# A change to a kernel

A Trainium2 kernel in raw Bass. Each change is traced through the code before it is run; then its result is given, and at the end why.

## The inputs

From the reference program:

~~~python
D_MODEL = 2048
BATCH = 1
SEQ = 256
DEPTH = 2
GRID_W = 64
CTX_LEN = 256
HD = 64
H_A = 8
D_A = H_A * HD
H_B = 12
HKV_B = 4
D_B = H_B * HD
KV_B = HKV_B * HD
H_C = 6
NOPE_C = 128
ROPE_DIM = 64
QK_C = NOPE_C + ROPE_DIM
V_C = 128
D_C = H_C * V_C
Q_LORA = 768
KV_LORA = 512
D_MIX = D_A + D_B + D_C
N_IN = 3 * D_A + D_B + 2 * KV_B + Q_LORA + KV_LORA + ROPE_DIM + D_MIX
NA_ROWS = 8
NA_COLS = 16
SW_WINDOW = 128
SW_BLOCK = 128
Q_BLOCK = 128
ROPE_BASE = 10000.0
ADA_SCALE = 0.5
EPS = 1e-6
NEG_INF = -1e30
DEPTH_2 = 1
N_META = 16
POOL_WIDTH = D_MODEL
POOL_WINDOWS = (2, 4, 8, 16)
N_POOL_GROUPS = len(POOL_WINDOWS)
POOL_GROUP = POOL_WIDTH // N_POOL_GROUPS
CONV_WIDTH = D_MODEL
CONV_K = 3
N_BRANCHES = 2
FFN_HIDDEN = ((8 * D_MODEL // 3 + 255) // 256) * 256
IN_PROJ_WIDTH = POOL_WIDTH + 3 * CONV_WIDTH + N_BRANCHES * D_MODEL
_drawn_inputs = setup_inputs
def setup_inputs(seed=0):
    out = dict(first_inputs(seed))
    for name, value in second_inputs(seed + 1).items():
        if name != "x":
            out[name + "_2"] = value
    return out
def setup_inputs(seed=0):
    import zlib
    import numpy as np
    out = dict(_drawn_inputs(seed))
    spreads = {}
    factors = {'norm_w': 8.0,
     'b_ada': 8.0,
     'qn_a': 8.0,
     'kn_a': 8.0,
     'rpb_a': 8.0,
     'qn_b': 8.0,
     'kn_b': 8.0,
     'sink_b': 8.0,
     'qa_norm': 8.0,
     'kva_norm': 8.0,
     'w_qb': 3.327,
     'qn_c': 8.0,
     'kn_c': 8.0,
     'norm_mix_g_2': 2.993,
     'b_gate_2': 8.0,
     'pool_scale_2': 47.021,
     'norm_ffn_g_2': 20.173,
     'norm_final_g_2': 7.772}
    for name, (base, spread) in spreads.items():
        noise = np.random.default_rng([zlib.crc32(name.encode()), seed]).standard_normal(out[name].shape)
        drawn = base * np.exp(spread * noise) if base else spread * noise
        out[name] = __import__('jax').numpy.asarray(drawn.astype(out[name].dtype))
    for name, factor in factors.items():
        out[name] = (out[name] * factor).astype(out[name].dtype)
    return out
~~~

## The kernel

This version passes the check below. Parts that the changes do not touch are left out, as marked.

~~~python
import concourse.bass as bass
import numpy as np
from concourse import mybir
F32 = mybir.dt.float32
F32R = mybir.dt.float32r
ALU = mybir.AluOpType
ACT = mybir.ActivationFunctionType
AXX = mybir.AxisListType.X
P = 128
D = 2048
DT = D // P
L = 256
LC = 256
DEPTH = 2
HD = 64
H_A, H_B, HKV_B, H_C = 8, 12, 4, 6
NOPE, ROPE, V_C = 128, 64, 128
QK_C = NOPE + ROPE
Q_LORA, KV_LORA = 768, 512
GRID_W, NA_COLS, NA_ROWS = 64, 16, 8
SW = 128
META = 16
N2 = META + L
FFN = 5632
FT = FFN // P
WINDOWS = (2, 4, 8, 16)
EPS = 1e-6
NEG = -1e30
CH = 1024
RING = 4
T_QA, T_QB, T_CQ, T_KA, T_VA, T_KB, T_VB, T_CKV, T_KPE = 0, 4, 10, 16, 20, 24, 26, 28, 32
NT = 33
T_QN, T_QR, T_KR, T_KN, T_VC = 0, 6, 10, 16, 22
T_COPY_C = (13, 14, 15, 28, 29, 30)
B_ORDER = [h for g in (0, 6) for a in range(g, g + 3) for h in (a, a + 3)]
def table(fields):
    at, out = 0, {}
    for name, n in fields:
        out[name] = (at, at + n)
        at += n
    return out, at
CONST, NCONST = table([
    ("ident", P), ("rev", P), ("rot", P), ("cos", L), ("sin", L), ("band", 2 * P), ("cols", L),
    ("pair", 66), ("cq", 34), ("ckv", 34), ("nope", 23), ("rope", 22), ("kpe", 12), ("mean", 1), ("sum4", 2), ("eps", 1)])
PARAM, NPARAM = table([
    ("b_ada", 2 * 48), ("norm_w", 2 * DT), ("qn_a", 2), ("kn_a", 2), ("qn_b", 2), ("kn_b", 2),
    ("qa_norm", 2 * 6), ("kva_norm", 2 * 4), ("qn_n", 2), ("qn_r", 2), ("kn_n", 2), ("kn_r", 2),
    ("sink", 2 * H_B), ("cond", 2 * DT), ("norm_mix", DT), ("b_gate", 2 * DT),
    ("pool_scale", DT), ("conv_w", 3 * DT), ("norm_ffn", DT), ("norm_final", DT)])
class Mark:
    __slots__ = ("of", "v")
    def __init__(self, of, v):
        self.of, self.v = of, v
class Count:
    def __init__(self, prog, handle=None, step=1):
        self.prog, self.handle, self.step, self.v = prog, handle, step, 0
        prog.counts.append(self)
    def inc(self, ins):
        ins.then_inc(self.handle, self.step)
        self.v += self.step
        m = Mark(self, self.v)
        self.prog.marks.append(m)
        return m
class Prog:
    def __init__(self, nc):
        self.nc, self.counts, self.marks = nc, [], []
        self.turn = None
        self.start, self.stride = {}, {}
        self.body = 0
        self.nsem = 0
    def sem(self, name, step=1):
        self.nsem += 1
        return Count(self, self.nc.alloc_semaphore(name), step)
    def value(self, of, v):
        if self.turn is None or v <= self.start[of] or not self.stride[of]:
            return v
        return v + (self.turn - 2) * self.stride[of]
    def wait(self, eng, *marks):
        best = {}
        for m in marks:
            if m is None:
                continue
            if isinstance(m, (list, tuple)):
                for x in m:
                    if x is not None and (x.of not in best or best[x.of] < x.v):
                        best[x.of] = x.v
            elif m.of not in best or best[m.of] < m.v:
                best[m.of] = m.v
        for of, v in best.items():
            eng.wait_ge(of.handle, self.value(of, v))
# ... lines 91 to 99 left out
        after = {c: c.v for c in self.counts}
# ... lines 101 to 113 left out
def host_chunks():
    out = []
    def stage(name, layer, kt, groups, mt):
        kpc = CH // (mt * P)
        for cols in groups:
            for k0 in range(0, kt, kpc):
                out.append((name, layer, k0, min(kpc, kt - k0), cols))
    def span(a, n):
        return [[(a + i, a + i + 512)] for i in range(0, n, 512)]
# ... lines 123 to 126 left out
    cq, ckv, kpe, z = 2816, 3584, 4096, 4160
# ... lines 128 to 130 left out
    def grouped(cols):
        flat = [c for a, b in cols for c in range(a, b, HD)]
        return [[(c, c + HD) for c in flat[i:i + 8]] for i in range(0, len(flat), 8)]
# ... lines 134 to 162 left out
def build(nc, stream, xT, metaT, const_d, param_d, sel_d, rpb_d, z_d, x_d, out_d, dbg=None):
    pr = Prog(nc)
    wait, value = pr.wait, pr.value
    SP, AC, VE, PO, PE = nc.sync, nc.scalar, nc.vector, nc.gpsimd, nc.tensor
    act_n, dve_n, pool_n, pe_n = (pr.sem(n) for n in ("act_n", "dve_n", "pool_n", "pe_n"))
    raw_n = [pr.sem(f"raw_n{i}", 16) for i in range(RING)]
    load_n = [pr.sem(f"load_n{i}", 16) for i in range(10)]
    store_n = [pr.sem(f"store_n{i}", 16) for i in range(4)]
    chunk = Count(pr)
    def act(ins):
        return act_n.inc(ins)
    def dve(ins):
        return dve_n.inc(ins)
    def pool(ins):
        return pool_n.inc(ins)
    def pe(ins):
        return pe_n.inc(ins)
    base = (nc.sbuf_base + 63) // 64 * 64
    place = [base]
    def region(nbytes):
        at = place[0]
        place[0] += (nbytes + 31) // 32 * 32
        return at
    def sb(name, shape, dt, at):
        n = 4 * int(np.prod(shape[1:]))
        assert at + n <= nc.sbuf_usable_end, (name, at + n)
        return nc.alloc_sbuf_tensor_at("sb_" + name, list(shape), dt, offset=at)
    def own(name, shape, dt=F32):
        return sb(name, shape, dt, region(4 * int(np.prod(shape[1:]))))
    const = own("const", [P, NCONST])
    param = own("param", [P, NPARAM])
# ... lines 194 to 198 left out
    nsink = own("nsink", [P, H_B])
    stat = own("stat", [P, 4, 4])
    raw = own("raw", [P, RING, CH])
    whi = own("whi", [P, RING, CH], F32R)
    wlo = own("wlo", [P, RING, CH], F32R)
    block = region(153600)
    HB = 16 * 512 * 4
    HH = sb("hi", [P, DT, 512], F32R, block)
    HL = sb("lo", [P, DT, 512], F32R, block + HB)
    T = sb("T", [P, NT, 512], F32, block + 2 * HB)
    tmp_at = block + 2 * HB + NT * 2048
    TMP = sb("tmp", [P, 10, 512], F32, tmp_at)
    arow = sb("arow", [4, 512], F32, tmp_at)
    sel = sb("sel", [32, 16, P], F32, tmp_at)
    bias = [sb(f"bias{t}", [P, H_A, L], F32, block + t * HB + 10 * 2048) for t in range(2)]
    ka_copy = sb("ka_copy", [P, 512], F32, block + 15 * 2048)
    NB = DT * N2 * 4
    PH = sb("pooled_hi", [P, DT, N2], F32R, block)
    PL = sb("pooled_lo", [P, DT, N2], F32R, block + NB)
    CHI = sb("conv_hi", [P, DT, N2], F32R, block + 2 * NB)
    CLO = sb("conv_lo", [P, DT, N2], F32R, block + 3 * NB)
    YA = sb("ya", [P, DT, N2], F32, block + 4 * NB)
    G4 = sb("g4", [P, 4, N2], F32, block + 5 * NB)
    FH = sb("ffn_hi", [P, FT, N2], F32R, block)
    FL = sb("ffn_lo", [P, FT, N2], F32R, block + FT * N2 * 4)
    hn_at = block + 2 * FT * N2 * 4
    NH = sb("hn_hi", [P, DT, N2], F32R, hn_at)
    NL = sb("hn_lo", [P, DT, N2], F32R, hn_at + NB)
    t3_at = hn_at + 2 * NB
    res_at = block + 153600 - NB
    assert t3_at + 4 * N2 * 4 <= res_at and block + 5 * NB + 4 * (N2 + 2) * 4 <= hn_at
    RES = sb("res", [P, DT, N2], F32, res_at)
    T2 = sb("tmp2", [P, 8, N2 + 16], F32, block + 3 * NB)
    T3 = sb("tmp3", [P, 4, N2], F32, t3_at)
    T4 = sb("tmp4", [P, 4, N2], F32, hn_at)
    CV = sb("cv", [P, 4, N2 + 2], F32, block + 5 * NB)
    PS = nc.alloc_psum_tensor("ps", [P, 8, 512], F32)
    def C(name, rows=P):
        a, b = CONST[name]
        return const[0:rows, a:b]
    def Pm(name, i, n=1):
        a = PARAM[name][0] + i
        return param[:, a:a + n]
    ident = C("ident")
    def load(q, eng, out, in_):
        return load_n[q].inc(eng.dma_start(out, in_))
    def store(q, eng, out, in_):
        return store_n[q].inc(eng.dma_start(out, in_))
    table_in = [load(0, PO, const[:, :], const_d), load(0, PO, param[:, :], param_d)][-1]
    raw_free = [None] * RING
    hl_free = [None] * RING
    st = {"pos": 0, "set": 0}
    def next_weights(width):
        s = st["pos"] % RING
        st["pos"] += 1
        wait(SP, raw_free[s])
        landed = raw_n[s].inc(SP.dma_start(raw[:, s, 0:width], stream[value(chunk, chunk.v)][:, 0:width]))
        chunk.v += 1
# ... lines 257 to 265 left out
    def flush(turn_shift=0):
        while pend:
            fn, g, bank0, done = pend.pop(0)
            set_free[bank0 // 4] = fn(g, bank0, done)
    def next_set():
        st["set"] ^= 1
        return 4 * (st["set"] ^ 1)
    def gemm(groups, kt, mt, n, hi, lo, evac, ready=None):
        kpc = CH // (mt * P)
        nch = -(-kt // kpc)
# ... lines 276 to 297 left out
        def turn(i):
            if pr.body:
                pend[:] = [(evac, 2 * (i - 1) + 1, pend[0][2], pend[0][3])]
            for u in range(2):
                one(2 * i + u, u, pr.body == 0 and isinstance(i, int) and i == 0 and u == 0)
# ... lines 303 to 320 left out
        for j, (name, scale) in enumerate((("qn_a", HD ** -0.5), ("qn_b", HD ** -0.5),
                                           ("qn_n", QK_C ** -0.5), ("qn_r", QK_C ** -0.5))):
# ... lines 323 to 327 left out
    def ada_evac(g, bank0, done):
        wait(AC, done, ada_last.get("turned"))
        row = act(AC.activation(arow[:, :], PS[0:4, bank0, :], ACT.Copy))
        wait(PE, row, ada_last.get("added"))
# ... lines 332 to 334 left out
        ada_last["turned"] = turned = pe(mm)
        wait(VE, turned)
        for s in range(2):
            added = dve(VE.tensor_tensor(ada_g[:, g, :, s], PS[:, bank0 + 1, s:8:2], b_ada_g[:, g, :], ALU.add))
# ... lines 339 to 361 left out
    def slot(name, n):
        r = ring.setdefault(name, [0, [None] * n])
        i = r[0] % n
        r[0] += 1
        return i, r
    def root(src, dst, marks, n, mean_scale=1.0):
        wait(AC, *marks)
        rows = dst.shape[0]
        r = act(AC.activation(dst, src, ACT.Sqrt, bias=C("eps", rows), scale=mean_scale))
        wait(VE, r)
        return dve(VE.reciprocal(dst, dst)), r
    def layer(l, x_tiles, x_ready):
        last = l == DEPTH - 1
        nq = L if last else L + LC
        streams = 1 if last else 2
# ... lines 377 to 421 left out
        def z_evac(g, bank0, done):
            wait(AC, done)
            for m in range(4):
                i = m % 2
                wait(AC, zr["free"][i])
                a = act(AC.activation(TMP[:, 6 + i, 0:nq], PS[:, bank0 + m, 0:nq], ACT.Silu))
                wait(PO, a)
                zr["free"][i] = store(i, PO, z_d[4 * g + m][:, 0:nq], TMP[:, 6 + i, 0:nq])
            return [a]
        def to_T(t0, n):
            def evac(g, bank0, done):
                wait(AC, done, x_kept)
                wait(VE, done, x_kept)
                for m in range(4):
                    dst = T[:, t0 + 4 * g + m, 0:n]
                    if m % 2:
                        a = act(AC.activation(dst, PS[:, bank0 + m, 0:n], ACT.Copy))
                    else:
                        v = dve(VE.tensor_copy(dst, PS[:, bank0 + m, 0:n]))
                return [a, v]
            return evac
# ... lines 443 to 446 left out
        def kpe_evac(g, bank0, done):
            wait(AC, done)
            return [act(AC.activation(T[:, T_KPE, :], PS[:, bank0, :], ACT.Copy))]
        gemm(1, DT, 1, 512, HH, HL, kpe_evac)
        z_stored = list(zr["free"])
        flush()
        proj = [set_free[0], set_free[1]]
        everything = lambda: [Mark(x, x.v) for x in (act_n, dve_n, pe_n, pool_n)]
# ... lines 455 to 463 left out
        sel_in = load(1, PO, sel[:, :, :], sel_d)
        wait(AC, all_done, z_stored)
        wait(PE, all_done)
        wait(VE, all_done)
        def fan_in(jobs, rows, lhs, nb):
            free = [None] * 3
            for n, (tile, kind, t, cols) in enumerate(jobs):
                i = n % 3
                wait(AC, free[i])
                a = act(AC.activation(TMP[:, 5 + i, 0:cols], T[:, tile, 0:cols], ACT.Square))
                wait(PE, a)
                free[i] = pe(PE.matmul(PS[0:rows, nb, 0:cols], lhs(kind, t), TMP[:, 5 + i, 0:cols],
                                       start=(n == 0), stop=(n == len(jobs) - 1)))
            return free[i]
        def lhs1(kind, t):
            a = CONST[kind][0]
            if kind == "pair":
                return const[:, a + 32 - 2 * t:a + 32 - 2 * t + 34]
            return const[:, a:a + 34]
        done = fan_in(jobs, 34, lhs1, 7)
        rr, _ = root(PS[0:34, 7, :], TMP[0:34, 4, :], [done], 512)
        weights = {T_QA: (wq8[:, 4 * l:4 * l + 1], 4), T_KA: (Pm("kn_a", l), 4),
                   T_QB: (wq8[:, 4 * l + 1:4 * l + 2], 6), T_KB: (Pm("kn_b", l), 2)}
        def spread(n, tile, lhs, rhs, wgt, cols, free, rows=slice(0, P), src=None):
            b = n % 4
            wait(PE, free[b])
            m = pe(PE.matmul(PS[:, b, 0:cols], lhs, rhs[:, 0:cols], start=True, stop=True))
            wait(VE, m)
            src = T[rows, tile, 0:cols] if src is None else src
            free[b] = dve(VE.scalar_tensor_tensor(T[rows, tile, 0:cols], src, wgt, PS[rows, b, 0:cols],
                                                  ALU.mult, ALU.mult))
            return free[b]
# ... lines 496 to 498 left out
        for n, (tile, kind, t, cols) in enumerate(jobs):
# ... lines 500 to 502 left out
            else:
# ... lines 504 to 507 left out
                normed[tile] = spread(n, tile, const[0:34, r:r + 1].to_broadcast([34, P]), TMP[0:34, 4, :],
                                      w_ap, cols, free)
        def rope(tiles, marks, tmp=(6, 7)):
            free = [None] * 4
            tf = [None] * 2
            out = {}
            for n, tile in enumerate(tiles):
                b, i = n % 4, n % 2
                wait(PE, free[b], marks[tile])
                m = pe(PE.matmul(PS[:, b, 0:L], C("rot"), T[:, tile, 0:L], start=True, stop=True))
                wait(VE, m, tf[i])
                v = dve(VE.tensor_tensor(TMP[:, tmp[i], 0:L], PS[:, b, 0:L], C("sin"), ALU.mult))
                free[b] = v
                wait(PO, m)
                c = pool(PO.tensor_tensor(T[:, tile, 0:L], T[:, tile, 0:L], C("cos"), ALU.mult))
                wait(VE, v, c)
                tf[i] = out[tile] = dve(VE.tensor_tensor(T[:, tile, 0:L], T[:, tile, 0:L],
                                                         TMP[:, tmp[i], 0:L], ALU.add))
            return out
        wait(PE, *[m for m in free])
        wait(VE, done)
        roped = rope([T_QB + t for t in range(6)] + [T_KB + t for t in range(2)], normed)
        def turn_values(t0, nf, marks):
            wait(PE, marks)
            flat = T[:, t0:t0 + nf, :].rearrange("p a b -> p (a b)")
            for t in range(4):
                for f in range(nf):
                    at = (t * nf + f) * P
                    mm = PE.transpose(PS[:, at // 512, at % 512:at % 512 + P],
                                      T[:, t0 + f, t * P:(t + 1) * P], ident)
            m = pe(mm)
            wait(AC, m)
            wait(VE, m)
            out = []
            for b in range(nf):
                if b % 2:
                    out.append(act(AC.activation(T[:, t0 + b, :], PS[:, b, :], ACT.Copy)))
                else:
                    out.append(dve(VE.tensor_copy(T[:, t0 + b, :], PS[:, b, :])))
            return out
        va_ready = turn_values(T_VA, 4, everything())
        vb_ready = turn_values(T_VB, 2, everything())
        wait(PO, everything())
        pad = 2 * GRID_W - 1
        for t in range(2):
            for half in range(2):
                for h in range(H_A):
                    off = ((l * H_A + h) * (2 * NA_ROWS - 1) + NA_ROWS - 1 - (2 * t + half)) * pad
                    src = bass.AP(rpb_d.tensor, off, [[1, 64], [pad, 4], [1, 64]])
                    bias_in = load(2 + t, PO, bias[t][64 * half:64 * half + 64, h, :].rearrange(
                        "p (a b) -> p a b", a=4), src)
        masked = []
        for t in range(2):
            wait(PO, Mark(load_n[2 + t], load_n[2 + t].v))
            for h in range(H_A):
                mk = pool(PO.tensor_tensor(bias[t][:, h, :], bias[t][:, h, :], C("cols"), ALU.add))
        masked = [mk]
        wait(VE, everything())
        wait(AC, everything())
        wait(PE, everything(), masked)
        wait(PO, *z_stored)
        ns = dve(VE.tensor_scalar(nsink[:, :], param[:, s0 + H_B * l:s0 + H_B * (l + 1)], -1.0, None, ALU.mult))
        wait(VE, ns)
        wait(AC, ns)
        state = {"S": [None] * 3, "P": [None] * 3, "PT": [None, None], "T": [None] * 2, "O": None,
                 "z": None, "stat": [None] * 4, "y": None, "copy": {}, "n": 0, "t": 0, "zin": None,
                 "qfree": None, "vfree": None, "ymark": None}
        queue = []
        def unit(u, terms, nk, sinks, turn):
            b = u % 3
            wait(PE, state["S"][b])
            for j, (lt, rt_, c0, cn) in enumerate(terms):
                mm = PE.matmul(PS[:, b, c0:c0 + cn], lt, rt_, start=(j == 0), stop=(j == len(terms) - 1),
                               skip_group_check=True)
            scored = pe(mm)
            i = u % 4
            wait(VE, scored, state["stat"][i])
            S = PS[:, b, 0:nk]
            mx = dve(VE.tensor_reduce(stat[:, i, 0:1], S, AXX, ALU.max, negate=True))
            if sinks is not None:
                wait(VE, mx)
                mx = dve(VE.tensor_tensor(stat[:, i, 0:1], stat[:, i, 0:1], sinks[0], ALU.min))
            wait(AC, mx, state["P"][b], state["stat"][i])
            ex = act(AC.activation(TMP[:, b, 0:nk], S, ACT.Exp, bias=stat[:, i, 0:1],
                                   accum_out=stat[:, i, 1:2]))
            state["S"][b] = ex
            if sinks is not None:
                ex = act(AC.activation(stat[:, i, 3:4], sinks[1], ACT.Exp, bias=stat[:, i, 0:1]))
                wait(VE, ex)
                sm = dve(VE.tensor_tensor(stat[:, i, 1:2], stat[:, i, 1:2], stat[:, i, 3:4], ALU.add))
                wait(VE, sm)
            else:
                wait(VE, ex)
            rc = dve(VE.reciprocal(stat[:, i, 2:3], stat[:, i, 1:2]))
            wait(VE, rc)
            pn = dve(VE.tensor_scalar(TMP[:, b, 0:nk], TMP[:, b, 0:nk], stat[:, i, 2:3], None, ALU.mult))
            state["stat"][i] = pn
            return b, pn
        def turned(u, b, pn, nk, pt, q0):
            tb = 3 + u % 2
            wait(PE, pn, state["T"][u % 2])
            for kt in range(nk // P):
                mm = PE.transpose(PS[:, tb, kt * P:(kt + 1) * P], TMP[:, b, kt * P:(kt + 1) * P], ident)
            m = pe(mm)
            state["P"][b] = m
            src = PS[:, tb, 0:nk].rearrange("p (a b) -> p a b", b=P)
            dst = pt[:, :, q0:q0 + P]
            if u % 2:
                wait(AC, m, state["PT"])
                e = act(AC.activation(dst, src, ACT.Copy))
            else:
                wait(VE, m, state["PT"])
                e = dve(VE.tensor_copy(dst, src))
            state["T"][u % 2] = e
            return e
        PTL = TMP[:, 8:10, :].rearrange("p a b -> p (a b)").rearrange("p (k q) -> p k q", q=256)
        PTC = TMP[:, 5, :].rearrange("p (k q) -> p k q", q=256)
        def y_tile(idx, turn, heads, score_terms, v_of, v_rows, y_index, sinks_of, zbuf):
            zi = load(zbuf + 2, PO, TMP[:, zbuf, 0:nq], z_d[y_index][:, 0:nq])
            zin = [zi]
            us = [(h, qt) for h in range(heads) for qt in range(2 * streams)]
            pt_marks = {}
            def after(u, h, qt, b, pn):
                ctx_ = qt >= 2
                nk = 256 if ctx_ else 512
                pt = PTC if ctx_ else PTL
                e = turned(u, b, pn, nk, pt, P * (qt % 2))
                pt_marks[(h, qt)] = e
                if qt % 2 == 0:
                    return
                wait(PE, pt_marks[(h, qt - 1)], pt_marks[(h, qt)])
                if h == 0 and not ctx_:
                    wait(PE, state["O"])
                c0 = 256 * ctx_
                kts = [2, 3] if ctx_ else [0, 1, 2, 3]
                for n, kt in enumerate(kts):
                    mm = PE.matmul(PS[v_rows(h), 5, c0:c0 + 256], v_of(h, kt), pt[:, n, :],
                                   start=(n == 0), stop=(n == len(kts) - 1))
                state["o_done"] = o_done = pe(mm)
                state["PT"][ctx_] = o_done
                if (h, qt) == us[-1]:
                    finish(o_done)
            def finish(o_done):
                wait(VE, o_done, zin, state["y"])
                y1 = dve(VE.tensor_tensor(TMP[:, 4, 0:nq], PS[:, 5, 0:nq], TMP[:, zbuf, 0:nq], ALU.mult))
                state["O"] = y1
                state["zfree"][zbuf] = y1
                wait(AC, y1)
                y2 = act(AC.activation(HH[:, y_index, 0:nq], TMP[:, 4, 0:nq], ACT.Copy))
                wait(VE, y2)
                state["y"] = dve(VE.tensor_tensor(HL[:, y_index, 0:nq], TMP[:, 4, 0:nq],
                                                  HH[:, y_index, 0:nq].bitcast(F32), ALU.subtract))
            for h, qt in us:
                u = state["n"]
                state["n"] += 1
                b, pn = unit(u, score_terms(h, qt), 256 if qt >= 2 else 512,
                             sinks_of(h) if sinks_of else None, turn)
                queue.append((after, (u, h, qt, b, pn)))
                if len(queue) > 1:
                    fn, args = queue.pop(0)
                    fn(*args)
        state["zfree"] = {6: None, 7: None}
        def drain():
            while queue:
                fn, args = queue.pop(0)
                fn(*args)
        def half(h):
            return slice(64 * (h % 2), 64 * (h % 2) + 64)
        for i in range(4):
            def terms(h, qt, i=i):
                q = T[half(h), T_QA + i, P * qt:P * qt + P]
                if qt >= 2:
                    return [(q, T[half(h), T_KA + i, 256:512], 0, 256)]
                return [(q, T[half(h), T_KA + i, :], 0, 512),
                        (C("rev"), bias[qt][:, 2 * i + h, :], 0, 256)]
            def v_of(h, kt, i=i):
                return T[:, T_VA + kt, P * i + 64 * h:P * i + 64 * h + 64]
            zb = 6 + i % 2
            wait(PO, state["zfree"][zb])
            y_tile(i, None, 2, terms, v_of, half, i, None, zb)
        for i in range(6):
            kvt = i // 3
            def terms(h, qt, i=i, kvt=kvt):
                q = T[half(h), T_QB + i, P * qt:P * qt + P]
                if qt >= 2:
                    return [(q, T[half(h), T_KB + kvt, 256:512], 0, 256)]
                a = CONST["band"][0] + P * qt
                return [(q, T[half(h), T_KB + kvt, :], 0, 512),
                        (ident, const[:, a:a + P], P * (1 - qt), P)]
            vflat = T[:, T_VB:T_VB + 2, :].rearrange("p a b -> p (a b)")
            def v_of(h, kt, kvt=kvt):
                c = 256 * kt + P * kvt + 64 * h
                return vflat[:, c:c + 64]
            def sinks_of(h, i=i):
                c = s0 + H_B * l + 2 * i + h
                return nsink[:, 2 * i + h:2 * i + h + 1], param[:, c:c + 1]
            zb = 6 + i % 2
            wait(PO, state["zfree"][zb])
            y_tile(i, None, 2, terms, v_of, half, 4 + i, sinks_of, zb)
        drain()
        def split_into(t0, n, cols, dst0):
            out = []
            wait(AC, everything())
            wait(VE, everything())
            for i in range(n):
                a = act(AC.activation(HH[:, dst0 + i, 0:cols], T[:, t0 + i, 0:cols], ACT.Copy))
                wait(VE, a)
                out.append(dve(VE.tensor_tensor(HL[:, dst0 + i, 0:cols], T[:, t0 + i, 0:cols],
                                                HH[:, dst0 + i, 0:cols].bitcast(F32), ALU.subtract)))
            return out
        def evac_c(t0, mt, n):
            def evac(g, bank0, done):
                wait(AC, done)
                wait(VE, done)
                marks = []
                for m in range(mt):
                    dst = T[:, t0 + mt * g + m, 0:n]
                    if m % 2:
                        marks.append(act(AC.activation(dst, PS[:, bank0 + m, 0:n], ACT.Copy)))
                    else:
                        marks.append(dve(VE.tensor_copy(dst, PS[:, bank0 + m, 0:n])))
                return marks
            return evac
        wait(PO, everything())
        sel_in = load(1, PO, sel[:, :, :], sel_d)
        cq_ready = split_into(T_CQ, 6, nq, 10)
        set_free[0] = set_free[1] = everything()
        gemm(3, 6, 3, nq, HH[:, 10:16, :], HL[:, 10:16, :], evac_c(0, 3, nq), cq_ready)
        flush()
        ckv_ready = split_into(T_CKV, 4, 512, 10)
        gemm(3, 4, 4, 512, HH[:, 10:14, :], HL[:, 10:14, :], evac_c(T_KN, 4, 512), ckv_ready)
        flush()
        wait(AC, everything())
        wait(PE, everything())
        wait(VE, everything())
        jobs = [(T_KN + h, "nope", 6 + h, 512) for h in range(6)] + [(T_KPE, "kpe", 0, 512)]
        jobs += [(T_QN + h, "nope", h, nq) for h in range(6)] + [(T_QR + t, "rope", t, nq) for t in range(3)]
        def lhs2(kind, t):
            a = CONST[kind][0]
            if kind == "nope":
                return const[:, a + 11 - t:a + 23 - t]
            if kind == "rope":
                return const[:, a + 10 - 2 * t:a + 22 - 2 * t]
            return const[:, a:a + 12]
# ... lines 752 to 759 left out
        for h in range(6):
            for tile, r, w_, cols in ((T_QN + h, h, wq8[:, 4 * l + 2:4 * l + 3], nq),
                                      (T_KN + h, 6 + h, Pm("kn_n", l), 512)):
                spread(n, tile, const[0:12, r:r + 1].to_broadcast([12, P]), TMP[0:12, 4, :], w_, cols, free)
                n += 1
        for t in range(3):
            marks[T_QR + t] = spread(n, T_QR + t, sel[0:12, t, :], TMP[0:12, 4, :], wq8[:, 4 * l + 3:4 * l + 4],
                                     nq, free)
            n += 1
        wait(PE, free)
        wait(VE, done)
        roped = rope([T_KPE] + [T_QR + t for t in range(3)], marks)
        wait(PE, everything())
        wait(VE, roped[T_KPE])
        free = [None] * 4
        for t in range(3):
            b = t
            m = pe(PE.matmul(PS[:, b, :], sel[0:12, 3 + t, :], TMP[0:12, 4, :], start=True, stop=True))
            wait(VE, m)
            dve(VE.tensor_tensor(T[:, T_KR + t, :], T[:, T_KPE, :], PS[:, b, :], ALU.mult))
        turn_values(T_VC, 6, everything())
        for e in (PE, VE, AC, PO):
            wait(e, everything())
        vcf = T[:, T_VC:T_VC + 6, :].rearrange("p a b -> p (a b)")
        for h_ in range(6):
            def terms(h, qt, h_=h_):
                q = slice(P * qt, P * qt + P)
                k = slice(256, 512) if qt >= 2 else slice(0, 512)
                n = 256 if qt >= 2 else 512
                return [(T[:, T_QN + h_, q], T[:, T_KN + h_, k], 0, n),
                        (T[half(h_), T_QR + h_ // 2, q], T[half(h_), T_KR + h_ // 2, k], 0, n)]
            def v_of(h, kt, h_=h_):
                c = 768 * kt + P * h_
                return vcf[:, c:c + P]
            zb = 6 + h_ % 2
            wait(PO, state["zfree"][zb])
            y_tile(h_, None, 1, terms, v_of, lambda h: slice(0, P), 10 + h_, None, zb)
        drain()
        wait(PO, everything())
        if l == 0:
            xo = [load(5, PO, T[:, 16:32, :], xT)]
        else:
            xo = [load(5, PO, T[:, 16:32, :], x_d)]
            meta_in = load(6, PO, RES[:, :, 0:META], metaT)
        set_free[0] = set_free[1] = everything()
        for e in (AC, VE, PO):
            wait(e, everything())
        x_new = []
        sq = {"free": [None, None], "acc": None, "n": 0}
        def out_evac(g, bank0, done):
            marks = []
            wait(VE, done, xo)
            for m in range(4):
                k = 4 * g + m
                for s in range(streams):
                    c = slice(256 * s, 256 * s + 256)
                    dst = RES[:, k, META:] if last else T[:, k, c]
                    v = dve(VE.scalar_tensor_tensor(dst, PS[:, bank0 + m, c],
                                                    ada[:, A0 + 2 * DT + k, s:s + 1], T[:, 16 + k, c],
                                                    ALU.mult, ALU.add))
                marks.append(v)
                x_new.append(v)
                if not last:
                    square_add(T[:, k, :], 512, v, k == 0, sq)
            return marks
# ... lines 825 to 834 left out
        return x_new
    def square_add(src, n, ready, first, sq, bufs=None, acc=None):
        bufs = bufs or [TMP[:, 8, :], TMP[:, 9, :]]
        acc = acc if acc is not None else TMP[:, 5, :]
# ... lines 839 to 848 left out
        sq["acc"] = sq["free"][i] = pool(PO.tensor_tensor(acc[:, 0:n], acc[:, 0:n], bufs[i][:, 0:n], ALU.add))
    def square_sum(src, n, ready):
        sq = {"free": [None, None], "acc": None, "n": 0}
        for k in range(DT):
            square_add(src(k), n, ready[k], k == 0, sq)
        return sq["acc"]
# ... lines 855 to 862 left out
def second(pr, env, x_new):
    nc = pr.nc
    wait = pr.wait
    SP, AC, VE, PO, PE = nc.sync, nc.scalar, nc.vector, nc.gpsimd, nc.tensor
    (act, dve, pool, pe, gemm, flush, C, Pm, PS, RES, NH, NL, PH, PL, CHI, CLO, YA, G4, FH, FL, T2, T3, T4, CV,
     set_free, square_add, ring, param, act_n, dve_n, pe_n, pool_n, store, out_d, root) = (
        env[k] for k in ("act dve pool pe gemm flush C Pm PS RES NH NL PH PL CHI CLO YA G4 FH FL T2 T3 T4 CV "
                         "set_free square_add ring param act_n dve_n pe_n pool_n store out_d root").split())
    N = N2
    everything = lambda: [Mark(x, x.v) for x in (act_n, dve_n, pe_n, pool_n)]
    norm_tmp = [T2[:, j, 0:N] for j in range(4)]
    last_tmp = [T4[:, j, :] for j in range(4)]
    def sync_all():
        for e in (AC, VE, PO, PE):
            wait(e, everything())
    def norm(acc, wname, hi, lo, hi_free=None, out=None, tmp=norm_tmp):
        ACC, RSTD = tmp[:2]
# ... lines 880 to 948 left out
    def ya_evac(gp):
        def evac(g, bank0, done):
            wait(VE, done)
            for m in range(4):
                k = 4 * gp + m
                v = dve(VE.tensor_scalar(YA[:, k, :], PS[:, bank0 + m, 0:N], Pm("pool_scale", k), None, ALU.mult))
            return [v]
        return evac
# ... lines 957 to 964 left out
    def gc_evac(g, bank0, done):
        wait(AC, done, zero, cf["conv"])
        out = []
        for m in range(4):
            a = act(AC.activation(CV[:, m, 2:2 + N], PS[:, bank0 + m, 0:N], ACT.Copy))
            cf["gc"][m] = a
        return [a]
    def v_evac(g, bank0, done):
        wait(VE, done, *cf["gc"])
        for m in range(4):
            v = dve(VE.tensor_tensor(CV[:, m, 2:2 + N], CV[:, m, 2:2 + N], PS[:, bank0 + m, 0:N], ALU.mult))
            cf["cv"][m] = v
        free = v
        return [free]
    def gb_evac(j):
        def evac(g, bank0, done):
            wait(VE, done, *cf["cv"])
            for m in range(4):
                k = 4 * j + m
                Y = T3[:, m % 2, 0:N]
# ... lines 985 to 1009 left out
        def evac(g, bank0, done):
            wait(AC, done)
            for m in range(4):
                k = 4 * j + m
                i = 2 + m % 2
                wait(AC, cf.get(("s", m % 2)))
                a = act(AC.activation(T3[:, i, 0:N], PS[:, bank0 + m, 0:N], ACT.Sigmoid, bias=Pm("b_gate", k)))
                wait(VE, a)
                cf[("s", m % 2)] = dve(VE.tensor_tensor(YA[:, k, :], YA[:, k, :], T3[:, i, 0:N], ALU.mult))
            gt["ya"] = cf[("s", 1)]
            return [a]
        return evac
    def gbr_evac(j):
        def evac(g, bank0, done):
            wait(AC, done, gt["g"])
            for m in range(4):
                a = act(AC.activation(G4[:, m, :], PS[:, bank0 + m, 0:N], ACT.Sigmoid,
                                      bias=Pm("b_gate", DT + 4 * j + m)))
            gt["gr"] = a
            return [a]
        return evac
    def mix_evac(j):
        def evac(g, bank0, done):
            wait(VE, done, gt["gr"], gt["ya"])
            for m in range(4):
                k = 4 * j + m
                Y = T3[:, m % 2, 0:N]
# ... lines 1037 to 1055 left out
    def add_evac(sq, tmp):
        def evac(g, bank0, done):
            wait(VE, done)
            for m in range(4):
                k = 4 * g + m
                v = dve(VE.tensor_tensor(RES[:, k, :], RES[:, k, :], PS[:, bank0 + m, 0:N], ALU.add))
                square_add(RES[:, k, :], N, v, k == 0, sq, tmp[2:], tmp[0])
            return [v]
        return evac
# ... lines 1065 to 1071 left out
    def ffn_evac(g, bank0, done):
        wait(AC, done)
        wait(VE, done)
        for m in range(2):
# ... lines 1076 to 1078 left out
            Y = T3[:, m, 0:N]
# ... lines 1080 to 1094 left out
    norm(sq["acc"], "norm_final", None, None, out=RES, tmp=last_tmp)
    wait(SP, *everything())
    o = store(3, SP, out_d, RES[:, :, META:])
    wait(SP, o)
    for e in (AC, VE, PO, PE):
        wait(e, o)
def constants():
    c = np.zeros((P, NCONST), np.float32)
    def put(name, v):
        a, b = CONST[name]
        c[:v.shape[0], a:b] = v
    i = np.arange(P)
    put("ident", np.eye(P, dtype=np.float32))
    rev = np.zeros((P, P), np.float32)
    rev[i, (i // 64) * 64 + 63 - i % 64] = 1
    put("rev", rev)
    rot = np.zeros((P, P), np.float32)
    for m in range(P):
        b = m % 64 // 16
        rot[m + 16 if b % 2 == 0 else m - 16, m] = -1 if b % 2 == 0 else 1
    put("rot", rot)
    t = np.arange(L)
    nf = ROPE // 4
    inv = np.float32(10000.0) ** (-np.arange(nf, dtype=np.float32) / np.float32(nf))
    ar = (t // GRID_W).astype(np.float32)[:, None] * inv
    ac = (t % GRID_W).astype(np.float32)[:, None] * inv
    ang = np.concatenate([ar, ar, ac, ac], axis=-1).T
    put("cos", np.tile(np.cos(ang), (2, 1)).astype(np.float32))
    put("sin", np.tile(np.sin(ang), (2, 1)).astype(np.float32))
    q = np.arange(L)
    band = np.where(np.abs(q[:, None] - q[None, :]) <= SW, 0.0, NEG).astype(np.float32)
    put("band", np.concatenate([band[:P, P:], band[P:, :P]], axis=1))
    qc = 63 - i % 64
    start = np.clip(qc - NA_COLS // 2, 0, GRID_W - NA_COLS)[:, None]
    kc = np.arange(GRID_W)[None, :]
    ok = (kc >= start) & (kc < start + NA_COLS)
    put("cols", np.tile(np.where(ok, 0.0, NEG), (1, 4)).astype(np.float32))
    halves = np.zeros((P, 2), np.float32)
    halves[:64, 0] = halves[64:, 1] = 1
    v = np.zeros((P, 66), np.float32)
    v[:, 32:34] = halves / HD
    put("pair", v)
    v = np.zeros((P, 34), np.float32)
    v[:, 32] = 1 / Q_LORA
    put("cq", v)
    v = np.zeros((P, 34), np.float32)
    v[:, 33] = 1 / KV_LORA
    put("ckv", v)
    v = np.zeros((P, 23), np.float32)
    v[:, 11] = 1 / QK_C
    put("nope", v)
    v = np.zeros((P, 22), np.float32)
    v[:, 10:12] = halves / QK_C
    put("rope", v)
    v = np.zeros((P, 12), np.float32)
    v[:, 6:] = 1 / (2 * QK_C)
    put("kpe", v)
    put("mean", np.full((P, 1), 1 / D, np.float32))
    put("sum4", np.tile(np.eye(2, dtype=np.float32), (2, 1)))
    put("eps", np.full((P, 1), EPS, np.float32))
    sel = np.zeros((32, 16, P), np.float32)
    for t in range(16):
        sel[2 * t, t, :64] = sel[2 * t + 1, t, 64:] = 1
    return c, sel
def pack(inputs):
    f = {k: np.asarray(v) for k, v in inputs.items()}
    entries = host_chunks()
    stream = np.zeros((len(entries), P, CH), np.float32)
    y_rows = list(range(512)) + [512 + h * HD + d for h in B_ORDER for d in range(HD)] + list(range(1280, 2048))
    w_out = f["w_out"][:, y_rows, :]
    for n, (name, layer, k0, nk, cols) in enumerate(entries):
        w = w_out if name == "w_out" else f[name]
        if layer is not None:
            w = w[layer]
        blk = w[k0 * P:(k0 + nk) * P].reshape(nk, P, -1)
# ... lines 1170 to 1172 left out
        for a, b in cols:
            dst[:, :, at:at + b - a] = blk[:, :, a:b].transpose(1, 0, 2)
            at += b - a
    par = np.zeros((P, NPARAM), np.float32)
    def put(name, v):
        a, b = PARAM[name]
        par[:, a:b] = v
    def cols(v):
        return v.reshape(-1, P).T
    put("b_ada", cols(f["b_ada"]))
    put("norm_w", cols(f["norm_w"]))
    for n in ("qn_a", "kn_a", "qn_b", "kn_b"):
        put(n, np.tile(f[n].T, (2, 1)))
    put("qa_norm", cols(f["qa_norm"]))
    put("kva_norm", cols(f["kva_norm"]))
    for n in ("qn", "kn"):
        put(n + "_n", f[n + "_c"][:, :NOPE].T)
        put(n + "_r", np.tile(f[n + "_c"][:, NOPE:].T, (2, 1)))
# ... lines 1191 to 1197 left out
    put("norm_ffn", cols(f["norm_ffn_g_2"]))
    put("norm_final", cols(f["norm_final_g_2"]))
    def tokens(x):
        return np.ascontiguousarray(x.T.reshape(DT, P, -1).transpose(1, 0, 2))
    xT = tokens(np.concatenate([f["x"][0], f["ctx"][0]], axis=0))
    metaT = tokens(f["meta_tokens_2"])
    rpb = np.zeros((DEPTH, H_A, 2 * NA_ROWS - 1, 2 * GRID_W - 1), np.float32)
    rpb[..., GRID_W - NA_COLS:GRID_W + NA_COLS - 1] = f["rpb_a"]
    const, sel = constants()
    return {"stream": stream, "xT": xT, "metaT": metaT, "const": const, "param": par, "sel": sel, "rpb": rpb}
def program(nc, arrays):
    a = {n: nc.dram_tensor(f"in_{n}", v.shape, F32, kind="ExternalInput").ap() for n, v in arrays.items()}
    z_d = nc.dram_tensor("z_scratch", (DT, P, 512), F32, kind="Internal").ap()
    x_d = nc.dram_tensor("x_scratch", (P, DT, 512), F32, kind="Internal").ap()
    out = nc.dram_tensor("out", (P, DT, L), F32, kind="ExternalOutput").ap()
    build(nc, a["stream"], a["xT"], a["metaT"], a["const"], a["param"], a["sel"], a["rpb"], z_d, x_d, out)
def kernel(**inputs):
    import concourse.bacc as bacc
    from concourse.bass_utils import run_bass_kernel_spmd
    nc = bacc.Bacc("TRN2", target_bir_lowering=False, num_devices=1)
    arrays = pack(inputs)
    program(nc, arrays)
    r = run_bass_kernel_spmd(nc, [{f"in_{n}": v for n, v in arrays.items()}], core_ids=[0])
    out = r.results[0]["out"]
    return np.ascontiguousarray(out.transpose(1, 0, 2).reshape(D, L).T).reshape(1, L, D)
~~~

## The check

Each version is built for the chip and then run in the instruction-level simulator with its race detector on. The run must end, and the outputs must be finite and agree with the reference within bounds. A version can fail by a data race, a semaphore race, a deadlock, NaN or inf, wrong values, a read of memory that it has not written, or a refusal by the build. The simulator fills memory that was never written with NaN and refuses most reads of bytes that still belong to an earlier tile.

## Change 1, to the kernel above

~~~diff
--- before.py
+++ after.py
@@ -40,8 +40,8 @@
         at += n
     return out, at
 CONST, NCONST = table([
-    ("ident", P), ("rev", P), ("rot", P), ("cos", L), ("sin", L), ("band", 2 * P), ("cols", L),
-    ("pair", 66), ("cq", 34), ("ckv", 34), ("nope", 23), ("rope", 22), ("kpe", 12), ("mean", 1), ("sum4", 2), ("eps", 1)])
+    ("ident", P), ("rev", P), ("rot", P), ("cos", L), ("sin", L), ("band", 2 * P), ("cols", GRID_W),
+    ("pair", 66), ("cq", 34), ("ckv", 34), ("nope", 23), ("rope", 22), ("kpe", 12), ("mean", 1), ("halves", 2), ("sum4", 2), ("eps", 1)])
 PARAM, NPARAM = table([
     ("b_ada", 2 * 48), ("norm_w", 2 * DT), ("qn_a", 2), ("kn_a", 2), ("qn_b", 2), ("kn_b", 2),
     ("qa_norm", 2 * 6), ("kva_norm", 2 * 4), ("qn_n", 2), ("qn_r", 2), ("kn_n", 2), ("kn_r", 2),
@@ -210,8 +210,9 @@
     TMP = sb("tmp", [P, 10, 512], F32, tmp_at)
     arow = sb("arow", [4, 512], F32, tmp_at)
     sel = sb("sel", [32, 16, P], F32, tmp_at)
-    bias = [sb(f"bias{t}", [P, H_A, L], F32, block + t * HB + 10 * 2048) for t in range(2)]
-    ka_copy = sb("ka_copy", [P, 512], F32, block + 15 * 2048)
+    bias = [sb(f"bias{t}", [P, 4 * H_A, GRID_W], F32, block + t * HB + 10 * 2048) for t in range(2)]
+    q_up = sb("q_up", [P, 2, 512], F32, block + 14 * 2048)
+    pt_up = sb("pt_up", [P, 4, 256], F32, block + HB + 14 * 2048)
     NB = DT * N2 * 4
     PH = sb("pooled_hi", [P, DT, N2], F32R, block)
     PL = sb("pooled_lo", [P, DT, N2], F32R, block + NB)
@@ -547,31 +548,27 @@
             return out
         va_ready = turn_values(T_VA, 4, everything())
         vb_ready = turn_values(T_VB, 2, everything())
-        wait(PO, everything())
+        wait(SP, everything())
         pad = 2 * GRID_W - 1
         for t in range(2):
             for half in range(2):
-                for h in range(H_A):
-                    off = ((l * H_A + h) * (2 * NA_ROWS - 1) + NA_ROWS - 1 - (2 * t + half)) * pad
-                    src = bass.AP(rpb_d.tensor, off, [[1, 64], [pad, 4], [1, 64]])
-                    bias_in = load(2 + t, PO, bias[t][64 * half:64 * half + 64, h, :].rearrange(
-                        "p (a b) -> p a b", a=4), src)
+                off = (l * (2 * NA_ROWS - 1) + NA_ROWS - 1 - (2 * t + half)) * H_A * pad
+                src = bass.AP(rpb_d.tensor, off, [[1, 64], [pad, 4 * H_A], [1, 64]])
+                load(2 + t, SP, bias[t][64 * half:64 * half + 64, :, :], src)
         masked = []
         for t in range(2):
-            wait(PO, Mark(load_n[2 + t], load_n[2 + t].v))
-            for h in range(H_A):
-                mk = pool(PO.tensor_tensor(bias[t][:, h, :], bias[t][:, h, :], C("cols"), ALU.add))
-        masked = [mk]
+            wait(VE, Mark(load_n[2 + t], load_n[2 + t].v))
+            masked.append(dve(VE.tensor_tensor(bias[t][:, :, :], bias[t][:, :, :],
+                                               C("cols").unsqueeze(1).to_broadcast([P, 4 * H_A, 64]), ALU.add)))
         wait(VE, everything())
         wait(AC, everything())
         wait(PE, everything(), masked)
-        wait(PO, *z_stored)
+        wait(PO, everything(), *z_stored)
         ns = dve(VE.tensor_scalar(nsink[:, :], param[:, s0 + H_B * l:s0 + H_B * (l + 1)], -1.0, None, ALU.mult))
         wait(VE, ns)
         wait(AC, ns)
         state = {"S": [None] * 3, "P": [None] * 3, "PT": [None, None], "T": [None] * 2, "O": None,
-                 "z": None, "stat": [None] * 4, "y": None, "copy": {}, "n": 0, "t": 0, "zin": None,
-                 "qfree": None, "vfree": None, "ymark": None}
+                 "z": None, "stat": [None] * 4, "y": None, "copy": {}, "n": 0, "t": 0, "last_s": [None] * 2}
         queue = []
         def unit(u, terms, nk, sinks, turn):
             b = u % 3
@@ -603,7 +600,7 @@
             pn = dve(VE.tensor_scalar(TMP[:, b, 0:nk], TMP[:, b, 0:nk], stat[:, i, 2:3], None, ALU.mult))
             state["stat"][i] = pn
             return b, pn
-        def turned(u, b, pn, nk, pt, q0):
+        def turned(u, b, pn, nk, pt, q0, pt_free):
             tb = 3 + u % 2
             wait(PE, pn, state["T"][u % 2])
             for kt in range(nk // P):
@@ -613,37 +610,45 @@
             src = PS[:, tb, 0:nk].rearrange("p (a b) -> p a b", b=P)
             dst = pt[:, :, q0:q0 + P]
             if u % 2:
-                wait(AC, m, state["PT"])
+                wait(AC, m, pt_free)
                 e = act(AC.activation(dst, src, ACT.Copy))
             else:
-                wait(VE, m, state["PT"])
+                wait(VE, m, pt_free)
                 e = dve(VE.tensor_copy(dst, src))
             state["T"][u % 2] = e
             return e
         PTL = TMP[:, 8:10, :].rearrange("p a b -> p (a b)").rearrange("p (k q) -> p k q", q=256)
         PTC = TMP[:, 5, :].rearrange("p (k q) -> p k q", q=256)
+        PT = {(0, False): PTL, (0, True): PTC, (1, False): pt_up,
+              (1, True): TMP[:, 3, :].rearrange("p (k q) -> p k q", q=256)}
+        def halves_apart(i, tile):
+            wait(AC, state["last_s"][i % 2])
+            a = act(AC.activation(q_up[:, i % 2, 0:nq], T[:, tile, 0:nq], ACT.Copy, scale=C("halves")[:, 1:2]))
+            wait(AC, a)
+            state["q"] = act(AC.activation(T[:, tile, 0:nq], T[:, tile, 0:nq], ACT.Copy,
+                                           scale=C("halves")[:, 0:1]))
+            return state["q"]
         def y_tile(idx, turn, heads, score_terms, v_of, v_rows, y_index, sinks_of, zbuf):
             zi = load(zbuf + 2, PO, TMP[:, zbuf, 0:nq], z_d[y_index][:, 0:nq])
             zin = [zi]
-            us = [(h, qt) for h in range(heads) for qt in range(2 * streams)]
+            us = [(h, 2 * c + j) for c in range(streams) for h in range(heads) for j in range(2)]
             pt_marks = {}
             def after(u, h, qt, b, pn):
                 ctx_ = qt >= 2
-                nk = 256 if ctx_ else 512
-                pt = PTC if ctx_ else PTL
-                e = turned(u, b, pn, nk, pt, P * (qt % 2))
-                pt_marks[(h, qt)] = e
-                if qt % 2 == 0:
+                pt_marks[(h, qt)] = turned(u, b, pn, 256 if ctx_ else 512, PT[(h, ctx_)], P * (qt % 2),
+                                           state["PT"][ctx_])
+                if qt % 2 == 0 or h < heads - 1:
                     return
-                wait(PE, pt_marks[(h, qt - 1)], pt_marks[(h, qt)])
-                if h == 0 and not ctx_:
+                wait(PE, list(pt_marks.values()))
+                if not ctx_:
                     wait(PE, state["O"])
                 c0 = 256 * ctx_
                 kts = [2, 3] if ctx_ else [0, 1, 2, 3]
                 for n, kt in enumerate(kts):
-                    mm = PE.matmul(PS[v_rows(h), 5, c0:c0 + 256], v_of(h, kt), pt[:, n, :],
-                                   start=(n == 0), stop=(n == len(kts) - 1))
-                state["o_done"] = o_done = pe(mm)
+                    for hh in range(heads):
+                        mm = PE.matmul(PS[v_rows(hh), 5, c0:c0 + 256], v_of(hh, kt), PT[(hh, ctx_)][:, n, :],
+                                       start=(n == 0), stop=(n == len(kts) - 1))
+                o_done = pe(mm)
                 state["PT"][ctx_] = o_done
                 if (h, qt) == us[-1]:
                     finish(o_done)
@@ -662,8 +667,9 @@
                 state["n"] += 1
                 b, pn = unit(u, score_terms(h, qt), 256 if qt >= 2 else 512,
                              sinks_of(h) if sinks_of else None, turn)
+                state["scored"] = Mark(pe_n, pe_n.v)
                 queue.append((after, (u, h, qt, b, pn)))
-                if len(queue) > 1:
+                if len(queue) > 2:
                     fn, args = queue.pop(0)
                     fn(*args)
         state["zfree"] = {6: None, 7: None}
@@ -673,26 +679,35 @@
                 fn(*args)
         def half(h):
             return slice(64 * (h % 2), 64 * (h % 2) + 64)
+        q_tiles = [T_QA + i for i in range(4)] + [T_QB + i for i in range(6)]
+        q_apart = [halves_apart(0, q_tiles[0])]
+        def next_queries(n):
+            wait(PE, q_apart[n])
+            if n + 1 < len(q_tiles):
+                q_apart.append(halves_apart(n + 1, q_tiles[n + 1]))
         for i in range(4):
+            next_queries(i)
             def terms(h, qt, i=i):
-                q = T[half(h), T_QA + i, P * qt:P * qt + P]
+                q = (q_up[:, i % 2, :] if h else T[:, T_QA + i, :])[:, P * qt:P * qt + P]
                 if qt >= 2:
-                    return [(q, T[half(h), T_KA + i, 256:512], 0, 256)]
-                return [(q, T[half(h), T_KA + i, :], 0, 512),
-                        (C("rev"), bias[qt][:, 2 * i + h, :], 0, 256)]
+                    return [(q, T[:, T_KA + i, 256:512], 0, 256)]
+                return [(q, T[:, T_KA + i, :], 0, 512),
+                        (C("rev"), bias[qt][:, 2 * i + h::H_A, :], 0, 256)]
             def v_of(h, kt, i=i):
                 return T[:, T_VA + kt, P * i + 64 * h:P * i + 64 * h + 64]
             zb = 6 + i % 2
             wait(PO, state["zfree"][zb])
             y_tile(i, None, 2, terms, v_of, half, i, None, zb)
+            state["last_s"][i % 2] = state["scored"]
         for i in range(6):
             kvt = i // 3
+            next_queries(4 + i)
             def terms(h, qt, i=i, kvt=kvt):
-                q = T[half(h), T_QB + i, P * qt:P * qt + P]
+                q = (q_up[:, i % 2, :] if h else T[:, T_QB + i, :])[:, P * qt:P * qt + P]
                 if qt >= 2:
-                    return [(q, T[half(h), T_KB + kvt, 256:512], 0, 256)]
+                    return [(q, T[:, T_KB + kvt, 256:512], 0, 256)]
                 a = CONST["band"][0] + P * qt
-                return [(q, T[half(h), T_KB + kvt, :], 0, 512),
+                return [(q, T[:, T_KB + kvt, :], 0, 512),
                         (ident, const[:, a:a + P], P * (1 - qt), P)]
             vflat = T[:, T_VB:T_VB + 2, :].rearrange("p a b -> p (a b)")
             def v_of(h, kt, kvt=kvt):
@@ -704,6 +719,7 @@
             zb = 6 + i % 2
             wait(PO, state["zfree"][zb])
             y_tile(i, None, 2, terms, v_of, half, 4 + i, sinks_of, zb)
+            state["last_s"][i % 2] = state["scored"]
         drain()
         def split_into(t0, n, cols, dst0):
             out = []
@@ -780,6 +796,10 @@
         turn_values(T_VC, 6, everything())
         for e in (PE, VE, AC, PO):
             wait(e, everything())
+        for h_ in range(6):
+            qr = act(AC.activation(T[:, T_COPY_C[h_], 0:nq], T[:, T_QR + h_ // 2, 0:nq], ACT.Copy,
+                                   scale=C("halves")[:, h_ % 2:h_ % 2 + 1]))
+        wait(PE, qr)
         vcf = T[:, T_VC:T_VC + 6, :].rearrange("p a b -> p (a b)")
         for h_ in range(6):
             def terms(h, qt, h_=h_):
@@ -787,7 +807,7 @@
                 k = slice(256, 512) if qt >= 2 else slice(0, 512)
                 n = 256 if qt >= 2 else 512
                 return [(T[:, T_QN + h_, q], T[:, T_KN + h_, k], 0, n),
-                        (T[half(h_), T_QR + h_ // 2, q], T[half(h_), T_KR + h_ // 2, k], 0, n)]
+                        (T[:, T_COPY_C[h_], q], T[:, T_KR + h_ // 2, k], 0, n)]
             def v_of(h, kt, h_=h_):
                 c = 768 * kt + P * h_
                 return vcf[:, c:c + P]
@@ -1128,9 +1148,10 @@
     start = np.clip(qc - NA_COLS // 2, 0, GRID_W - NA_COLS)[:, None]
     kc = np.arange(GRID_W)[None, :]
     ok = (kc >= start) & (kc < start + NA_COLS)
-    put("cols", np.tile(np.where(ok, 0.0, NEG), (1, 4)).astype(np.float32))
+    put("cols", np.where(ok, 0.0, NEG).astype(np.float32))
     halves = np.zeros((P, 2), np.float32)
     halves[:64, 0] = halves[64:, 1] = 1
+    put("halves", halves)
     v = np.zeros((P, 66), np.float32)
     v[:, 32:34] = halves / HD
     put("pair", v)
@@ -1204,6 +1225,7 @@
     rpb = np.zeros((DEPTH, H_A, 2 * NA_ROWS - 1, 2 * GRID_W - 1), np.float32)
     rpb[..., GRID_W - NA_COLS:GRID_W + NA_COLS - 1] = f["rpb_a"]
     const, sel = constants()
+    rpb = np.ascontiguousarray(rpb.transpose(0, 2, 1, 3))
     return {"stream": stream, "xT": xT, "metaT": metaT, "const": const, "param": par, "sel": sel, "rpb": rpb}
 def program(nc, arrays):
     a = {n: nc.dram_tensor(f"in_{n}", v.shape, F32, kind="ExternalInput").ap() for n, v in arrays.items()}
~~~

### Trace

1. Hunks in order.
 - Const table: "cols" goes from 256 to 64 columns, and "halves" (2 columns) is added.
 - SBUF: `bias` becomes [P, 32, 64]; `q_up` and `pt_up` replace `ka_copy`.
 - Bias load: moved to SP, two DMAs per t, with a new `rpb` stride. The mask add moves from Pool to Vector with a broadcast operand.
 - `state`: some keys dropped, `last_s` added. `turned` takes `pt_free`. A `PT` table and `halves_apart` are new.
 - `y_tile`: new unit order, PV matmuls of both heads together in bank 5, queue depth 2.
 - A and B terms use all 128 partitions with a masked q; `next_queries` is added.
 - C: masked copies of QR in `T_COPY_C`.
 - Host: "cols", "halves", and the `rpb` transpose.

2. Do the new buffers overlap anything live? `bias[t]` takes 32*64*4 = 8192 bytes at tile 10, so tiles 10 to 13 of HH or HL. `q_up` takes 4096 bytes at HH tiles 14 and 15, ending at block+32768 = HL. `pt_up` takes 4096 bytes at HL tiles 14 and 15, ending where T starts. `finish` in A and B writes HH/HL 0 to 9. `split_into` writes from tile 10 only after `wait(AC, everything())` and `wait(VE, everything())`, and these cover PE's last reads. The regions are disjoint. The const table shrinks, so space is no question.

3. Is the `rpb` address right? The array is now (2, 15, 8, 127). The offset is (15l + 7 - (2t+half))*8*127, and step pad with count 32 walks index 8a+h. The slice `bias[qt][:, 2 * i + h::H_A, :]` picks a = 0..3 of head 2i+h, giving [P, 4, 64], which is 256 elements for a 256-column output. The old form took rows 7-(2t+half)+a of head h, so the values are the same. The largest index, at l=1, t=0, half=0, is 22352+3937+126 = 26415, below 30480. It is in bounds.

4. Are the SP loads ordered? `wait(SP, everything())` precedes them, so the gemm reads of HH/HL tiles are complete. `load_n[2+t]` gains 32 per layer from two DMAs, and Vector waits on the full total, so no partial count is taken for completion. SP waits only for marks already issued, so no cycle forms with later weight loads. `next_weights` is partly left out, but its printed SP instructions come in program order.

5. Mask operands: in0 is [P,32,64]; in1 is [P,64] unsqueezed and broadcast with step 0. Both are in SBUF at partition 0, which avoids the differing-quadrant hazard that the Trainium skill describes for VectorE. PE then waits on `everything(), masked`.

6. The removed Pool wait: was anything left uncovered? Pool's next work is the z load into TMP 6 or 7, which rope used. `wait(PO, everything(), *z_stored)` now stands before it. Closed.

7. `halves_apart(0)`: ACT has passed everything. It writes q_up slot 0 from T_QA, waits on that, then scales T in place. Tile n calls `wait(PE, q_apart[n])` and then prepares n+1. For n=1, slot 0 is rewritten; its last reader was tile 0, and `last_s[0]` is tile 0's final `scored` mark. For n=4 (B, i=0), it prepares global index 5 in slot 1, last read by A tile 3, so `last_s[1]` applies. B's local i has the same parity as 4+i. At n=9, nothing follows. The T tile rewritten is that of n+1, which PE has not yet read for scores.

8. Values: h=0 reads T times halves column 0 (rows 0 to 63), and h=1 reads q_up times column 1. The products with the other half's keys are zero on finite data, so each score equals the old 64-row one. In layer 1, nq = 256 and only qt 0 and 1 are read. In layer 0, all 512 columns are written.

9. Queue depth 2 against three S/P buffers. Units 0, 1, 2 use b = 0, 1, 2; after unit 2, `after(0)` is popped and sets `state["P"][0]`. Unit 3 then waits on it before Exp writes TMP 0. S bank 0 waits on Exp of unit 0, which itself followed the max. stat slot u%4 waits on `pn` of u-4. Transpose banks 3 and 4 wait on the copy of u-2. Nothing is overtaken.

10. Is `zfree` late in the shortest tile? Layer 1 in C has two units per tile. Tile 0 has units 0 and 1; tile 1's unit 2 pops `after(0)`, and unit 3 pops `after(1)` with `finish`. Tile 2 then waits on `zfree[6]`, already set by tile 0. It closes exactly, with nothing to spare.

11. PT buffers. Four are in use: PTL (TMP 8, 9), PTC (TMP 5), pt_up, and TMP 3. P buffers are TMP 0 to 2, y1 is TMP 4, and z is TMP 6 and 7. TMP 3 shares bytes with `sel`, which is read before the barriers and reloaded only after `drain()` and `wait(PO, everything())`. `pt_free` is read when `turned` is called, after the previous PV of that kind was issued, since afters pop in order. The mark is PE's count after both heads, so it covers both buffers.

12. Bank 5. Order is (0,0),(1,... as (h,qt): (0,0),(0,1),(1,0),(1,1),(0,2),(0,3),(1,2),(1,3).
 Correction of that listing: the eight pairs are (0,0),(0,1),(1,0),(1,1),(0,2),(0,3),(1,2),(1,3); PV runs at (1,1) and (1,3), with `finish` at the latter. PE waits on every pt mark, and on `state["O"]` before the non-context write. Heads now alternate with two groups open: rows 0:64 and 64:128. Does the second `start` clear the first group's bits? The Trainium skill on PSUM says the cleared zone is bank times written quadrants, and groups in different quadrants are independent. The context start comes after the first pair of groups has ended. These are column tiles, not row tiles, so sharing the bank is allowed. The values hold; whether the check objects to the two open groups is not shown by the code.

13. C copies: tiles 13, 14, 15 and 28, 29, 30. QN 0 to 5, QR 6 to 8, KR 10 to 12, KN 16 to 21, VC 22 to 27 and KPE 32 are elsewhere; CQ and CKV, the former owners, have been split. ACT writes after its barrier, and `wait(PE, qr)` covers all six in order. Column h_%2 matches `half(h_)`; KR is written on all partitions and 512 columns. The later x load over T 16 to 31 comes after `wait(PO, everything())`.

14. Dropped state keys (`zin`, `qfree`, `vfree`, `ymark`, `o_done`) have no printed reader. "halves" is put into the table before use.

15. Weighing: no fault found. The riskiest new access is the interleaved pair of accumulation groups in bank 5, closed by `PS[v_rows(hh), 5, c0:c0 + 256]` landing in separate quadrants. Next is the `q_up` rewrite, closed by `wait(AC, state["last_s"][i % 2])`. What remains is the check's behaviour over the strided 3-D moving operand and the open groups. The forecast is a pass.

Verdict before the run: it passes the check (chance of passing: 83 in 100).

### Result

The version passed the check.

## Why change 1 passed

A near version failed with a data race:

~~~text
RaceCondition: Single-core race (core 0)
WRITE(sb_tmp_64) without proper synchronization with prior op READ(sb_tmp_64) which is DVE instruction #451, but this WRITE is only synchronized with DVE instructions through #448. The current op is SDMA packets on SWDGE queue 0 (qPoolDynamic) engines 0,1,2,3,4,5,6,7,8,9,10,11,12,13,14,15 (#20 on engine 0).
Prior Instruction I-5253 : DVE TensorTensor wait:S[pool_n]>=20 out=[dt.float32@sb_T_63_set+4096:[[16896, 128], [1, 256]]] in=[dt.float32@sb_T_63_set+4096:[[16896, 128], [1, 256]], dt.float32@sb_tmp_64_set+3072:[[5120, 128], [1, 256]]] op=AluOpType.add  update:S[dve_n]++1
[cut]
~~~

From that version to this one:

~~~diff
--- before.py
+++ after.py
@@ -564,5 +564,5 @@
         wait(AC, everything())
         wait(PE, everything(), masked)
-        wait(PO, *z_stored)
+        wait(PO, everything(), *z_stored)
         ns = dve(VE.tensor_scalar(nsink[:, :], param[:, s0 + H_B * l:s0 + H_B * (l + 1)], -1.0, None, ALU.mult))
         wait(VE, ns)
~~~

The easiest place to break was Pool's order before the first z load. The old kernel had `wait(PO, everything())` ahead of the Pool-issued bias loads. This change moves those loads to SP and the mask add to Vector, so that wait becomes `wait(SP, everything())`. Pool's next work is `load(zbuf + 2, PO, TMP[:, zbuf, 0:nq], ...)` with zbuf 6. Rope used TMP 6 as scratch, and its Pool multiply waits only for the PE mark `m`, never for Vector's final add.

The near version had only `wait(PO, *z_stored)`. Its message names a Vector add reading `sb_tmp` at +3072, which is 3072/512 = tile 6, and writing `sb_T` at +4096, tile 8: rope's n = 4. Likely the bound #448 is the n = 3 multiply, known to Pool through the PE matmul of n = 7 that waited on `free[3]`; the n = 4 add comes three Vector instructions later, #451. The SWDGE write is likely that z load.

The passing line `wait(PO, everything(), *z_stored)` restores the order by covering every Vector mark so far. The deciding rule, that an overwrite must be synchronized with the prior read, comes from the message.

On a chip. No chip run of this version is shown, and a pass in the simulator leaves that open.

The trace in hindsight. The forecast was right. Step 6 decided it: it named rope's use of TMP 6 and 7 and the Pool wait that replaces the removed one, though it closed briefly and step 15 ranked bank 5 as riskier. The recount agrees: largest `rpb` index 22352 + 3937 + 126 = 26415, below 30480; `load_n[2+t]` gains 32 per layer. The result settles, for build and simulator, the doubt about the strided moving operand and the two open groups in bank 5. Step 4 touches the partly left-out `next_weights` but rests on printed lines.

To carry over. When loads and arithmetic move from one queue to another, list the waits that leave with them and check that the old queue's next write, here a DMA into reused scratch, still waits for the last reader.
